# A change to a kernel

A Trainium2 kernel in Tile. Each change is traced through the code before it is run; then its result is given, and at the end why.

## The inputs

From the reference program:

~~~python
D_MODEL = 1024
BATCH = 1
SEQ = 512
DEPTH = 2
N_MIXERS = 2
SSM_GROUP = 16
SSM_GROUPS = D_MODEL // SSM_GROUP
SSM_STATE = 64
CONV_WIDTH = 3
FFN_HIDDEN = ((8 * D_MODEL + 3 * 256 - 1) // (3 * 256)) * 256
N_SSM_LAYERS = (DEPTH + 1) // 2
N_CONV_LAYERS = DEPTH // 2
RMS_EPS = 1e-6
DT_MIN = 1e-3
DT_MAX = 1e-1
kernel_name = "hybrid_s5_shortconv_adaln"
_drawn_inputs = setup_inputs
def setup_inputs(seed: int = 0) -> dict:
    key = jax.random.key(seed)
    ks = jax.random.split(key, 24)
    D, G, P, H, F = D_MODEL, SSM_GROUPS, SSM_STATE, SSM_GROUP, FFN_HIDDEN
    nrm = jax.random.normal
    x = nrm(ks[0], (BATCH, SEQ, D), jnp.float32)
    c = nrm(ks[1], (BATCH, D), jnp.float32)
    norm1_g = 1.0 + 0.02 * nrm(ks[2], (DEPTH, D), jnp.float32)
    norm2_g = 1.0 + 0.02 * nrm(ks[3], (DEPTH, D), jnp.float32)
    w_ada = 0.5 * D ** -0.5 * nrm(ks[4], (DEPTH, D, 6 * D), jnp.float32)
    b_ada = 0.01 * nrm(ks[5], (DEPTH, 6 * D), jnp.float32)
    n_idx = jnp.arange(P, dtype=jnp.float32)
    ssm_a_re = -0.5 + 0.01 * nrm(ks[6], (N_SSM_LAYERS, G, P), jnp.float32)
    ssm_a_im = math.pi * n_idx + 0.01 * nrm(ks[7], (N_SSM_LAYERS, G, P), jnp.float32)
    ssm_log_step = jax.random.uniform(ks[8], (N_SSM_LAYERS, G), jnp.float32,
                                      math.log(DT_MIN), math.log(DT_MAX))
    ssm_b_re = (2 * H) ** -0.5 * nrm(ks[9], (N_SSM_LAYERS, G, P, H), jnp.float32)
    ssm_b_im = (2 * H) ** -0.5 * nrm(ks[10], (N_SSM_LAYERS, G, P, H), jnp.float32)
    ssm_c_re = (2 * P) ** -0.5 * nrm(ks[11], (N_SSM_LAYERS, G, H, P), jnp.float32)
    ssm_c_im = (2 * P) ** -0.5 * nrm(ks[12], (N_SSM_LAYERS, G, H, P), jnp.float32)
    ssm_d = nrm(ks[13], (N_SSM_LAYERS, D), jnp.float32)
    ssm_w_out = D ** -0.5 * nrm(ks[14], (N_SSM_LAYERS, D, 2 * D), jnp.float32)
    conv_w_in = D ** -0.5 * nrm(ks[15], (N_CONV_LAYERS, D, 3 * D), jnp.float32)
    conv_w = CONV_WIDTH ** -0.5 * nrm(ks[16], (N_CONV_LAYERS, CONV_WIDTH, D), jnp.float32)
    conv_w_out = D ** -0.5 * nrm(ks[17], (N_CONV_LAYERS, D, D), jnp.float32)
    w_ffn_in = D ** -0.5 * nrm(ks[18], (DEPTH, D, 2 * F), jnp.float32)
    w_ffn_out = F ** -0.5 * nrm(ks[19], (DEPTH, F, D), jnp.float32)
    final_g = 1.0 + 0.02 * nrm(ks[20], (D,), jnp.float32)
    return {"x": x, "c": c, "norm1_g": norm1_g, "norm2_g": norm2_g,
            "w_ada": w_ada, "b_ada": b_ada,
            "ssm_a_re": ssm_a_re, "ssm_a_im": ssm_a_im, "ssm_log_step": ssm_log_step,
            "ssm_b_re": ssm_b_re, "ssm_b_im": ssm_b_im,
            "ssm_c_re": ssm_c_re, "ssm_c_im": ssm_c_im,
            "ssm_d": ssm_d, "ssm_w_out": ssm_w_out,
            "conv_w_in": conv_w_in, "conv_w": conv_w, "conv_w_out": conv_w_out,
            "w_ffn_in": w_ffn_in, "w_ffn_out": w_ffn_out, "final_g": final_g}
def setup_inputs(seed=0):
    import zlib
    import numpy as np
    out = dict(_drawn_inputs(seed))
    spreads = {}
    factors = {'norm1_g': 4.748,
     'norm2_g': 6.627,
     'b_ada': 3.072,
     'ssm_a_re': 64.0,
     'ssm_a_im': 51.432,
     'ssm_log_step': 58.864,
     'ssm_b_re': 64.0,
     'ssm_b_im': 64.0,
     'ssm_c_re': 64.0,
     'ssm_c_im': 64.0,
     'final_g': 8.783}
    for name, (base, spread) in spreads.items():
        noise = np.random.default_rng([zlib.crc32(name.encode()), seed]).standard_normal(out[name].shape)
        drawn = base * np.exp(spread * noise) if base else spread * noise
        out[name] = __import__('jax').numpy.asarray(drawn.astype(out[name].dtype))
    for name, factor in factors.items():
        out[name] = (out[name] * factor).astype(out[name].dtype)
    return out
~~~

## The kernel

This version passes the check below. Parts that the changes do not touch are left out, as marked.

~~~python
import math
from contextlib import ExitStack
import concourse.bass as bass
import concourse.tile as tile
from concourse import mybir
from concourse._compat import with_exitstack
F32 = mybir.dt.float32
F32R = mybir.dt.float32r
I32 = mybir.dt.int32
AF = mybir.ActivationFunctionType
ALU = mybir.AluOpType
AX = mybir.AxisListType
PSUM = bass.MemoryType.PSUM
P = 128
D = 1024
T = 512
TH = T // 2
KD = D // P
F = 2816
FP = F // 256
CH = 8
NC = T // CH
EPS = 1e-6
# ... lines 24 to 35 left out
def common(tc, ctx):
# ... lines 37 to 39 left out
    e.V, e.A, e.G, e.PE, e.SP = nc.vector, nc.scalar, nc.gpsimd, nc.tensor, nc.sync
    e.cst = ctx.enter_context(tc.tile_pool(name="cst", bufs=1))
    e.wp = ctx.enter_context(tc.tile_pool(name="wp", bufs=5))
    e.bp = ctx.enter_context(tc.tile_pool(name="bp", bufs=6))
    e.pp = ctx.enter_context(tc.tile_pool(name="pp", bufs=8, space=PSUM))
    def ps(name):
        return e.pp.tile([P, 512], F32, tag="p", name=name)
    def big(name, dt=F32, pool=None):
        return (pool or e.bp).tile([P, 4096], dt, tag="big", name=name)
    def slot(shape, name, dt=F32):
        e.nslot += 1
        return e.wp.tile(shape, dt, tag=("hi", "lo")[e.nslot % 2], name=name)
    def raw(shape, name):
        return e.wp.tile(shape, F32, tag="raw", bufs=Weights.RAW, name=name)
    e.nslot, e.raw = 0, raw
    def tt(out, a, b, op, eng=None):
        (eng or e.V).tensor_tensor(out=out, in0=a, in1=b, op=op)
    e.ps, e.big, e.slot, e.tt = ps, big, slot, tt
    e.mul = lambda o, a, b, eng=None: tt(o, a, b, ALU.mult, eng)
    e.add = lambda o, a, b, eng=None: tt(o, a, b, ALU.add, eng)
    e.sub = lambda o, a, b, eng=None: tt(o, a, b, ALU.subtract, eng)
    e.stt = lambda o, a, s, b, op0, op1: e.V.scalar_tensor_tensor(out=o, in0=a, scalar=s, in1=b, op0=op0, op1=op1)
    e.ts = lambda o, a, s1, s2, op0, op1: e.V.tensor_scalar(out=o, in0=a, scalar1=s1, scalar2=s2, op0=op0, op1=op1)
    e.mm = lambda o, l, r, start, stop: e.PE.matmul(out=o, lhsT=l, rhs=r, start=start, stop=stop)
    e.tr = lambda o, i, idn: e.PE.transpose(out=o, in_=i, identity=idn)
    e.cp = lambda o, i: e.A.activation(out=o, in_=i, func=AF.Copy)
    e.vcp = lambda o, i: e.V.tensor_copy(out=o, in_=i)
    e.ident = e.cst.tile([P, P], F32, name="ident")
    e.ones1 = e.cst.tile([P, 2], F32, name="ones1")
    e.xT = e.cst.tile([P, KD, T], F32, name="xT")
    e.cvec = e.cst.tile([P, KD], F32, name="cvec")
    e.vec1 = e.cst.tile([P, 128], F32, name="vec1")
    e.vec2 = e.cst.tile([P, 40], F32, name="vec2")
    e.nst = e.cst.tile([P, 3, 8], F32, name="nst")
    return e
class Weights:
# ... lines 76 to 78 left out
        self.e, self.src, self.raw, self.t, self.nd, self.np, self.pos = e, [], {}, {}, 0, 0, 0
    def add(self, w, n0, k0, k1):
        self.src.append(w[k0 * P:k1 * P, n0:n0 + 256])
    def dma(self, i):
        while self.nd <= min(i, len(self.src) - 1):
            ap = self.src[self.nd]
            t = self.e.wp.tile([P, ap.shape[0] // P, 256], F32, tag="raw", bufs=self.RAW, name=f"wr{self.nd}")
            self.e.SP.dma_start(out=t, in_=ap.rearrange("(k p) n -> p k n", p=P))
            self.raw[self.nd] = t
            self.nd += 1
    def prep(self, i):
        e = self.e
        while self.np <= min(i, len(self.src) - 1):
            self.dma(self.np)
            r = self.raw.pop(self.np)
            pool = self.wx if self.wx and self.np % (self.BUF + self.EXTRA) < self.EXTRA else e.wp
            hi = pool.tile(list(r.shape), F32R, tag="hi", name=f"wh{self.np}")
            lo = pool.tile(list(r.shape), F32R, tag="lo", name=f"wl{self.np}")
            e.cp(hi, r)
            e.sub(lo, r, f32(hi))
# ... lines 99 to 101 left out
    def get(self, n):
        self.prep(self.pos + self.BUF + (self.EXTRA if self.wx else 0) - 1)
        r = [self.t.pop(self.pos + i) for i in range(n)]
        self.pos += n
        return r
class Ada:
# ... lines 108 to 111 left out
    def step(self, n=1):
        e = self.e
        self.finish()
        for _ in range(n):
            if not self.todo:
                return
            i, m, k = self.todo.pop(0)
            if k == 0:
                self.buf = e.big(f"ada{i}{m}").rearrange("p (s n) -> p s n", s=4)
            acc, r = self.buf[:, 0], self.buf[:, 1 + k % 3]
            e.SP.dma_start(out=r, in_=e.w_ada[i, k * P:(k + 1) * P, m * D:(m + 1) * D])
            if k == 0:
                e.V.tensor_scalar_mul(out=acc, in0=r, scalar1=e.cvec[:, 0:1])
            else:
                e.stt(acc, r, e.cvec[:, k:k + 1], acc, ALU.mult, ALU.add)
            if k == KD - 1:
                self.fin.append((i, m, acc))
                return
    def finish(self):
        e = self.e
        while self.fin:
            i, m, acc = self.fin.pop(0)
            ps = e.ps(f"adaps{i}{m}")
            for o in range(KD):
                e.mm(ps[:, o:o + 1], acc[:, o * P:(o + 1) * P], e.ones1[:, 0:1], True, True)
            v, b0 = e.mods[(i, m)], e.VB[(i, m)]
            e.add(v, ps[:, 0:KD], e.vec1[:, b0:b0 + KD])
# ... lines 139 to 152 stand in the diff
                 ssm_a_re, ssm_a_im, ssm_log_step, ssm_b_re, ssm_b_im, ssm_c_re, ssm_c_im,
                 ssm_d, ssm_w_out, conv_w_in, conv_w, conv_w_out,
                 w_ffn_in, w_ffn_out, final_g, out):
    e = common(tc, ctx)
    nc = tc.nc
    V, A, PE, SP = e.V, e.A, e.PE, e.SP
    e.w_ada = w_ada
    e.args = dict(x=x, c=c, norm1_g=norm1_g, norm2_g=norm2_g, w_ada=w_ada, b_ada=b_ada, a_re=ssm_a_re[0],
                  a_im=ssm_a_im[0], ls=ssm_log_step[0], b=(ssm_b_re[0], ssm_b_im[0]), c_=(ssm_c_re[0], ssm_c_im[0]),
                  d=ssm_d[0], conv_w=conv_w, final_g=final_g)
    e.VB = {(0, 2): 0, (0, 3): 8, (0, 4): 16, (0, 5): 24}
# ... lines 164 to 172 left out
    for kh in range(2):
        for h in range(2):
            ws.add(wo, h * D, kh * 4, kh * 4 + 4)
    for o in range(1, PAIRS):
        for kh in range(2):
            for h in range(2):
                ws.add(wo, h * D + o * 256, kh * 4, kh * 4 + 4)
# ... lines 180 to 192 left out
    for o in range(PAIRS):
        for kh in range(2):
            for s in (1, 2):
                ws.add(conv_w_in[0], s * D + o * 256, kh * 4, kh * 4 + 4)
# ... lines 197 to 202 left out
    SL = (slice(0, T), slice(0, TH), slice(TH, T))
    def width(s):
        return T if s == 0 else TH
    def acc3(ps, w, kk, n0, r, start, stop):
        wh, wl = w[0][:, kk, n0:n0 + P], w[1][:, kk, n0:n0 + P]
        e.mm(ps, wh, r[0], start, False)
        e.mm(ps, wl, r[0], False, False)
        e.mm(ps, wh, r[1], False, stop)
    def group(units, nk, rhs, s, tiles=None, kouter=False, hook=None, first=True, last=True):
# ... lines 212 to 214 left out
        ks = [(u, kk) for u in range(len(units[0])) for kk in range(units[0][u][0].shape[1])]
# ... lines 216 to 235 left out
    with tc.manual_schedule():
        yrhs = lambda k, s: (ssm.yT[k // 4][:, 0, k % 4, SL[s]], ssm.yT[k // 4][:, 1, k % 4, SL[s]])
        ssm = Ssm(e)
        def first(kh, tiles=None):
            u = getu(2, 1, True)
            return group(u, 1, lambda k, s: yrhs(4 * kh + k, s), 0, tiles=tiles, kouter=True, first=kh == 0, last=kh == 1)
        yT, tiles = ssm.run(group, getu, first)
# ... lines 243 to 256 left out
        class Norm:
            def __init__(self, s, gs, sh, hi, lo):
                self.s, self.gs, self.sh, self.hi, self.lo = s, gs, sh, hi, lo
            def sums(self):
                self.ps = e.ps("ssq")
                o = (self.s - 1) * TH
                for b in range(2):
                    e.mm(self.ps[:, b:b + 1], accs[:, o + b * P:o + b * P + P], e.ones1[:, 0:1], True, True)
                self.y = rsqrt_small(e, 2, self.ps[:, 0:2], 1.0 / D)
# ... lines 266 to 276 left out
        def transition(tail, fix, gs, sh, first):
# ... lines 278 to 280 left out
            n1, n2 = Norm(1, gs, sh, hi, lo), Norm(2, gs, sh, hi, lo)
# ... lines 282 to 306 left out
        class Ffn:
            def __init__(self, i):
                self.i, self.hid, self.units = i, {}, None
            def evac(self, f, tiles, s):
                g0, g1, u0, u1 = tiles
# ... lines 312 to 322 left out
            def first(self, s, rhs, hook):
                if self.units is None:
                    self.units = getu(2, 2, True)
                tiles = group(self.units, 2, rhs, s, kouter=True, hook=hook)
                self.evac(0, tiles, s)
# ... lines 328 to 373 left out
        st = {}
        def glu_tail(s, hook, tiles=None):
# ... lines 376 to 382 left out
        hi, lo, rhs = transition(glu_tail, glu_fix, mods[(0, 4)], mods[(0, 3)], f0.first)
# ... lines 384 to 420 left out
        hi, lo, rhs = transition(f0.tail, f0.fix, mods[(1, 1)], mods[(1, 0)], conv_first)
# ... lines 422 to 432 left out
        def conv_fix(j, tiles, s, k=None):
# ... lines 434 to 444 left out
        def conv_tail(s, hook, tiles=None):
            if s == 1:
                st["u"] = getu(2, 2, False)
            return group(st["u"], 2, zrhs, s, tiles=tiles, hook=hook)
        f1 = Ffn(1)
        hi, lo, rhs = transition(conv_tail, conv_fix, mods[(1, 4)], mods[(1, 3)], f1.first)
        f1.body(rhs, 0)
        ov = out[0].rearrange("(c j) d -> j c d", j=CH)
        xg = {s: e.big(f"xg{s}").rearrange("p (k t) -> p k t", k=KD) for s in (1, 2)}
# ... lines 454 to 456 left out
        def fin_scale(k, s):
            A.activation(out=xg[s][:, k, 0:TH], in_=xT[:, k, SL[s]], func=AF.Copy, scale=e.vec2[:, 24 + k:25 + k])
        def fin_out(n, s):
            for b in range(2):
                yo = e.slot([P, D], "yo")
                for h in range(2):
                    ps = e.ps("yt")
                    for q in range(4):
                        e.tr(ps[:, q * P:(q + 1) * P], xg[s][:, 4 * h + q, b * P:(b + 1) * P], e.ident)
                    if h == 0:
                        A.activation(out=yo[:, 0:512], in_=ps, func=AF.Copy, scale=n.y[:, b:b + 1])
                    else:
                        V.tensor_scalar_mul(out=yo[:, 512:1024], in0=ps, scalar1=n.y[:, b:b + 1])
                j0 = (s - 1) * 4 + 2 * b
                for jj in range(2):
                    (SP if jj == 0 else A).dma_start(out=ov[j0 + jj], in_=yo[jj * NC:(jj + 1) * NC, :])
        n1, n2 = Norm(1, None, None, None, None), Norm(2, None, None, None, None)
# ... lines 474 to 476 left out
        tiles = f1.tail(1, None)
# ... lines 478 to 480 left out
        def hook(j):
            if j == 0:
                n1.sums()
            fin_fix(j, t2, 2)
            if j == 2:
                fin_out(n1, 1)
        f1.tail(2, hook, t2)
        n2.sums()
        fin_out(n2, 2)
class Ssm:
    def __init__(self, e):
        self.e = e
    def run(self, group, getu, first):
        e = self.e
        with e.tc.tile_pool(name="sp", bufs=1) as sp:
            self.sp = sp
# ... lines 497 to 528 stand in the diff
            self.scan(1)
            e.ws.prep(3)
            st = first(0)
            self.y_inter(1)
        return self.yT, st
    def loads(self):
        e, sp, a = self.e, self.sp, self.e.args
        V, A, G, SP = e.V, e.A, e.G, e.SP
        self.nat = sp.tile([64, 2, 64], F32, name="nat")
        self.ls = sp.tile([64, 1], F32, name="ls")
        self.crow = sp.tile([8, P], F32, name="crow")
        r128 = lambda ap: ap.rearrange("(k p) -> k p", p=P)
        SP.dma_start(out=self.nat[:, 0], in_=a["a_re"])
# ... lines 542 to 547 stand in the diff
        for hf in range(2):
# ... lines 549 to 563 stand in the diff
        G.affine_select(out=e.ident, in_=e.ident, compare_op=ALU.not_equal, fill=1.0, base=0, pattern=[[-1, P]],
                        channel_multiplier=1)
        V.memset(e.ones1, 1.0)
        A.dma_start(out=self.dn[:, 112:128], in_=a["d"].rearrange("(g h) -> g h", h=16))
        self.vr1 = sp.tile([P, P], F32, name="vr1")
        self.vr2 = sp.tile([32, P], F32, name="vr2")
        G.dma_start(out=self.vr2[0:16, :], in_=r128(a["b_ada"][0, 0:2 * D]))
        G.dma_start(out=self.vr2[16:24, :], in_=r128(a["norm1_g"][0]))
        G.dma_start(out=self.vr2[24:32, :], in_=r128(a["final_g"]))
        G.dma_start(out=self.vr1[0:32, :], in_=r128(a["b_ada"][0, 2 * D:]))
        G.dma_start(out=self.vr1[32:80, :], in_=r128(a["b_ada"][1]))
        G.dma_start(out=self.vr1[80:88, :], in_=r128(a["norm1_g"][1]))
        G.dma_start(out=self.vr1[88:104, :], in_=a["norm2_g"].rearrange("i (k p) -> (i k) p", p=P))
        G.dma_start(out=self.vr1[104:128, :], in_=a["conv_w"][0].rearrange("w (k p) -> (w k) p", p=P))
        self.au = [(m, hf, kp) for hf in range(2) for m in (1, 0) for kp in range(4)]
# ... lines 579 to 584 stand in the diff
            m, hf, kp = self.au[self.an]
            t = e.slot([P, 2, 512], f"aw{self.an}")
            c0 = m * D + hf * 512
            e.SP.dma_start(out=t, in_=e.w_ada[0, kp * 256:kp * 256 + 256, c0:c0 + 512].rearrange("(k p) n -> p k n", p=P))
            self.aw[self.an] = t
            self.an += 1
    def consts(self):
        e, sp, V = self.e, self.sp, self.e.V
        idn = e.ident
        self.mask8 = sp.tile([P, 8], F32, name="mask8")
        self.selg = sp.tile([P, 2], F32, name="selg")
        self.s16 = sp.tile([P, 16], F32, name="s16")
        self.s64 = sp.tile([P, 64], F32, name="s64")
        self.selh = sp.tile([P, 8, 16], F32, name="selh")
        self.selc = sp.tile([P, 2, 64], F32, name="selc")
        red = lambda o, i: V.tensor_reduce(out=o, in_=i, axis=AX.X, op=ALU.add)
        red(self.selg, idn.rearrange("p (c b z) -> p c b z", c=2, b=2)[:, :, :, 0])
        red(self.mask8, idn.rearrange("p (g h) -> p g h", h=16))
        red(self.s16, idn.rearrange("p (g h) -> p h g", h=16))
        red(self.s64, idn.rearrange("p (t c) -> p c t", t=2))
        e.vcp(self.selh, self.s16.unsqueeze(1).to_broadcast([P, 8, 16]))
        e.vcp(self.selc, self.s64.unsqueeze(1).to_broadcast([P, 2, 64]))
    def params(self):
        e, sp, V = self.e, self.sp, self.e.V
        mul, add, sub, stt, ts = e.mul, e.add, e.sub, e.stt, e.ts
        ps = e.ps("aps")
        idg = e.ident[0:64, 0:64].rearrange("p (f t g) -> p t f g", f=2, t=2)
        for q in (2, 0, 1):
            for t in range(2):
                lhs = self.ls.to_broadcast([64, 64]) if q == 2 else self.nat[:, q]
                e.mm(ps[t * 64:t * 64 + 64, q * 32:q * 32 + 32], lhs, idg[:, t], True, True)
        pc = e.ps("cps")
        e.tr(pc[:, 0:8], self.crow, e.ident[0:8, 0:8])
        e.A.activation(out=e.cvec, in_=pc[:, 0:8], func=AF.Silu)
        scr = sp.tile([P, 27, 32], F32, name="scr")
        (LR, LI, DT, X1, X2, X3, Y1, Y2, Y3, N1, TH_, RR, ZZ, SN, CS, MG, AR, AI, DEN, QR, QI, T1, T2, T3, T4, T5,
         T6) = (scr[:, i, :] for i in range(27))
        it = sp.tile([P, 2, 32], I32, name="it")
        def expf(out, src, X1, X2, X3, it):
            co = [1.0 / math.factorial(k) for k in range(8)]
            ops = [
                lambda: ts(X1, src, -88.0, 88.0, ALU.max, ALU.min),
                lambda: ts(X3, X1, LOG2E, MAGIC, ALU.mult, ALU.add),
                lambda: V.tensor_scalar_sub(out=X3, in0=X3, scalar1=MAGIC),
                lambda: stt(X2, X3, -LN2_HI, X1, ALU.mult, ALU.add),
                lambda: stt(X2, X3, -LN2_LO, X2, ALU.mult, ALU.add),
                lambda: V.tensor_scalar_mul(out=X1, in0=X2, scalar1=co[7]),
                lambda: ts(it, X3, 127.0, 8388608.0, ALU.add, ALU.mult)]
            for k in range(6, 0, -1):
# ... lines 634 to 644 stand in the diff
               lambda: mul(DEN, LR, LR),
               lambda: mul(T2, LI, LI),
               lambda: None,
               lambda: add(DEN, DEN, T2),
               lambda: None,
               lambda: V.reciprocal(out=DEN, in_=DEN)])
        sc_ = [(-1.0) ** k / math.factorial(2 * k + 1) for k in range(7)]
        cc_ = [(-1.0) ** k / math.factorial(2 * k) for k in range(8)]
        mul(TH_, LI, DT)
        mul(MG, LR, DT)
        ang = [lambda: ts(N1, TH_, INV2PI, MAGIC, ALU.mult, ALU.add),
               lambda: V.tensor_scalar_sub(out=N1, in0=N1, scalar1=MAGIC),
               lambda: stt(RR, N1, -TWO_PI[0], TH_, ALU.mult, ALU.add),
               lambda: stt(RR, N1, -TWO_PI[1], RR, ALU.mult, ALU.add),
               lambda: stt(RR, N1, -TWO_PI[2], RR, ALU.mult, ALU.add),
               lambda: V.tensor_scalar_mul(out=RR, in0=RR, scalar1=0.5),
               lambda: mul(ZZ, RR, RR)]
        n = len(ang)
        sn = [lambda: V.tensor_scalar_mul(out=SN, in0=ZZ, scalar1=sc_[6])]
        cs = [lambda: V.tensor_scalar_mul(out=CS, in0=ZZ, scalar1=cc_[7])]
        for k in range(6, 0, -1):
            if k < 6:
                sn.append(lambda k=k: stt(SN, SN, sc_[k], ZZ, ALU.add, ALU.mult))
            cs.append(lambda k=k: stt(CS, CS, cc_[k], ZZ, ALU.add, ALU.mult))
        sn.append(lambda: stt(SN, SN, 1.0, RR, ALU.add, ALU.mult))
        ex = expf(MG, MG, Y1, Y2, Y3, it[:, 1])
        weave(ang, ex[:n])
        weave(sn, cs, ex[n:])
        pw = self.pw = sp.tile([P, 2, 8, 32], F32, name="pw")
        AR, AI = pw[:, 0, 7, :], pw[:, 1, 7, :]
        weave([lambda: stt(T4, CS, 1.0, SN, ALU.add, ALU.mult), lambda: stt(AI, T4, 2.0, MG, ALU.mult, ALU.mult)],
              [lambda: mul(T1, SN, SN), lambda: ts(T1, T1, -2.0, 1.0, ALU.mult, ALU.add), lambda: mul(AR, T1, MG)])
        self.ptmp = sp.tile([P, 2, 4, 32], F32, name="ptmp")
        def cm(n, k):
            d, s = slice(8 - k - n, 8 - k), slice(8 - n, 8)
            br = pw[:, 0, 8 - k:9 - k, :].to_broadcast([P, n, 32])
            bi = pw[:, 1, 8 - k:9 - k, :].to_broadcast([P, n, 32])
            t0, t1 = self.ptmp[:, 0, 0:n, :], self.ptmp[:, 1, 0:n, :]
            return [lambda: mul(t0, pw[:, 1, s, :], bi),
                    lambda: mul(t1, pw[:, 1, s, :], br),
                    lambda: mul(pw[:, 0, d, :], pw[:, 0, s, :], br),
                    lambda: mul(pw[:, 1, d, :], pw[:, 0, s, :], bi),
                    lambda: sub(pw[:, 0, d, :], pw[:, 0, d, :], t0),
                    lambda: add(pw[:, 1, d, :], pw[:, 1, d, :], t1)]
        qs = [lambda: V.tensor_scalar_sub(out=T1, in0=AR, scalar1=1.0),
              lambda: mul(T3, AI, LI),
              lambda: mul(T5, AI, LR),
              lambda: mul(T2, T1, LR),
              lambda: mul(T6, T1, LI),
              lambda: add(T2, T2, T3),
              lambda: sub(T5, T5, T6),
              lambda: mul(QR, T2, DEN),
              lambda: mul(QI, T5, DEN)]
# ... lines 698 to 704 stand in the diff
        bps = [e.ps("bps0"), e.ps("bps1")]
        bn = self.bnat.rearrange("p r t q h -> p r (t q) h")
        for r in range(2):
            for h in range(16):
                e.tr(bps[r][:, h * 32:h * 32 + 32], bn[0:32, r, :, h], idn[0:32, 0:32])
        bt = [b.rearrange("p (h g) -> p g h", g=32) for b in bps]
# ... lines 711 to 717 stand in the diff
        mul(tmp[:, 1], qi, bt[0])
        sub(self.bs[:, 0], self.bs[:, 0], tmp[:, 0])
        mul(self.bs[:, 1], qr, bt[1])
        add(self.bs[:, 1], self.bs[:, 1], tmp[:, 1])
        for op in self.cm(4, 4):
# ... lines 723 to 728 stand in the diff
                for b in range(2):
                    for t in range(2):
                        e.mm(cps[r][t * 64:t * 64 + 64, (f * 2 + b) * P:(f * 2 + b) * P + P],
                             self.cnat[:, r, f * 4 + t * 2 + b], idn, True, True)
        ct = e.slot([P, 1024], "ct").rearrange("p (r g h) -> p r g h", r=2, h=16)
        self.ct = ct
        self.ctb = [e.raw([P, 32, 2, 16], f"ctb{r}") for r in range(2)]
        for r in range(2):
            s = 1.0 if r == 0 else -1.0
            e.G.memset(self.ctb[r], 0.0)
            src = cps[r].rearrange("p (g h) -> p g h", h=16)
            e.A.activation(out=ct[:, r], in_=src, func=AF.Copy, scale=s)
            for t in range(2):
                q = slice(t * 64, t * 64 + 64)
                e.A.activation(out=self.ctb[r][q, :, t, :], in_=src[q], func=AF.Copy, scale=s)
        ps = e.ps("dps")
        e.tr(ps[:, 0:64], self.dn, idn[0:64, 0:64])
        e.tr(ps[:, 64:96], self.vr2, idn[0:32, 0:32])
        e.tr(ps[:, 128:256], self.vr1, idn)
        self.dcol = sp.tile([P, 64], F32, name="dcol")
# ... lines 749 to 755 stand in the diff
        pr, pi = self.pw[:, 0, 0, :], self.pw[:, 1, 0, :]
        T1, T2 = self.scr[:, 24, :], self.scr[:, 25, :]
        for lv in range(4):
            h = lambda z: z.rearrange("p (f g) -> p f g", f=2)
            cl = self.co[:, lv].rearrange("p f r s g -> p r s f g")
            e.cp(cl[:, 0, 0], h(pr))
            e.A.activation(out=cl[:, 0, 1], in_=h(pi), func=AF.Copy, scale=-1.0)
            e.cp(cl[:, 1, 0], h(pi))
            e.cp(cl[:, 1, 1], h(pr))
            if lv < 3:
                nr, ni = self.scr[:, 2 * lv, :], self.scr[:, 2 * lv + 1, :]
                e.mul(T1, pr, pr)
                e.mul(T2, pi, pi)
                e.stt(ni, pr, 2.0, pi, ALU.mult, ALU.mult)
                e.sub(nr, T1, T2)
                pr, pi = nr, ni
# ... lines 772 to 807 stand in the diff
            for q in range(2):
                for jq in range(2):
                    ps = e.ps("xtp")
                    for j in range(4):
# ... lines 812 to 831 stand in the diff
        e.cp(ge, self.gps[s])
        ps = e.ps("gcol")
        for z in range(2):
            for o in range(4):
                c0 = z * 256 + (o % 2) * P
                e.mm(ps[:, z * 4 + o:z * 4 + o + 1], ge[:, c0:c0 + P], self.selg[:, o // 2:o // 2 + 1], True, True)
        return ps
    def gemv_fin(self, hf):
        e = self.e
        ps = self.gemv_cols(hf)
        gm = self.sp.tile([P, 2, 4], F32, tag="gm", bufs=2, name="gm")
        e.add(gm[:, 0], ps[:, 0:4], e.vec2[:, 8 + hf * 4:12 + hf * 4])
        e.add(gm[:, 1], ps[:, 4:8], e.vec2[:, hf * 4:hf * 4 + 4])
        e.stt(gm[:, 0], gm[:, 0], 1.0, e.vec2[:, 16 + hf * 4:20 + hf * 4], ALU.add, ALU.mult)
        gx = self.sp.tile([P, 8, 8], F32, tag="gx", bufs=2, name="gx")
        e.mul(gx, gm.rearrange("p v k -> p (v k)").unsqueeze(2).to_broadcast([P, 8, 8]),
              self.mask8.unsqueeze(1).to_broadcast([P, 8, 8]))
        ps = e.ps("gup")
        e.mm(ps[:, 0:64], self.selh.rearrange("p j h -> p (j h)"), gx.rearrange("p a b -> p (a b)"), True, True)
        e.vcp(self.gu[:, hf].rearrange("p v g -> p (v g)"), ps[:, 0:64])
    def gemv_gate(self):
        e = self.e
        ps = self.gemv_cols(2)
# ... lines 855 to 895 stand in the diff
        self.w3[hf] = t
        sh = [P, 8, 8, 16]
        for r in range(2):
            for g0 in range(0, 16, 8):
                gs = slice(hf * 16 + g0, hf * 16 + g0 + 8)
                pr, pi = (self.pw[:, z, :, gs].rearrange("p j g -> p g j").unsqueeze(3).to_broadcast(sh) for z in range(2))
                m0, m1 = (self.ct[:, z, gs, :].unsqueeze(2).to_broadcast(sh) for z in (r, 1 - r))
                q = self.sp.tile([P, 1024], F32, tag="w3t", bufs=1, name="w3t").rearrange("p (g j h) -> p g j h", g=8, j=8)
                d = t[:, r, g0:g0 + 8]
                e.mul(q, pi, m1, e.G)
                e.mul(d, pr, m0, e.G)
                (e.add if r == 0 else e.sub)(d, d, q, e.G)
    def build_w1(self, hf):
        e = self.e
        t = e.big(f"w1{hf}", pool=self.sp if hf else None).rearrange("p (r g q) -> p r g q", g=16, r=2)
        self.w1[hf] = t
        for r in (0, 1):
            for g in range(0, 16, 4):
                ps = e.ps("w1p")
                for b in range(4):
# ... lines 916 to 923 stand in the diff
                gp = b * 4 + i
                for r in range(2):
                    for tq in range(2):
                        o = (r * 4 + i) * 64
                        e.mm(ps[tq * 64:tq * 64 + 64, o:o + 64], self.w1[hf][:, r, gp, tq * 64:tq * 64 + 64],
                             self.u[:, hf, tq * 16 + gp, :], True, True)
            src = ps.rearrange("p (r i c) -> p c r i", r=2, i=4)
            e.cp(t[:, 1:, :, b * 4:b * 4 + 4], src[:, 0:NC - 1])
    def krev(self, hf):
        e = self.e
        pk = e.ps("krp")
        for b in range(4):
            for i in range(4):
                gp = b * 4 + i
                for r in range(2):
# ... lines 939 to 947 stand in the diff
        pt = e.ps("krt")
        for b in range(4):
            e.tr(pt[:, b * P:b * P + P], ks[:, b * P:b * P + P], e.ident)
        e.add(kr, kr, pt.rearrange("p (b i t h) -> p t b i h", b=4, i=4, t=2))
        krf = kr.rearrange("p t b i h -> p (t b i) h")
        w = e.big(f"w2{hf}").rearrange("p (j g h) -> p j g h", j=CH, h=16)
        self.w2[hf] = w
        e.G.memset(w, 0.0)
        for j in range(CH):
            n = 16 * (j + 1)
            e.A.dma_start(out=w[0:n, CH - 1 - j], in_=krf[P - n:P])
    def y_intra(self, hf):
        e = self.e
        self.yp[hf] = []
        for b in range(4):
            ps = e.ps("yps")
            self.yp[hf].append(ps)
            for i in range(4):
                for t in range(2):
                    g = t * 16 + b * 4 + i
                    e.mm(ps[t * 64:t * 64 + 64, i * P:i * P + P], self.u[:, hf, g, :], self.w2[hf][:, :, g, :],
                         i == 0, False)
    def scan(self, hf):
        e = self.e
        X = self.sx[:, hf]
        if hf == 0:
            cf = e.ps("scc")[:, 0:256].rearrange("p (l r x) -> p l r x", l=4, r=2)
            e.vcp(cf, self.co[:, :, hf].rearrange("p l r s g -> p l r (s g)"))
        else:
            cf = self.co[:, :, hf].rearrange("p l r s g -> p l r (s g)")
        def step(src, dst, n, lv):
            for a in range(0, n, 8):
                b = min(n, a + 8)
                m = b - a
                if hf == 0:
                    q = e.ps("scq")[:, 0:64 * m]
                else:
                    q = e.slot([P, 512], "scq")[:, 0:64 * m]
                q = q.rearrange("p (n r x) -> p n r x", n=m, r=2)
                e.mul(q, src[:, a:b].rearrange("p n r g -> p n (r g)").unsqueeze(2).to_broadcast([P, m, 2, 32]),
                      cf[:, lv].unsqueeze(1).to_broadcast([P, m, 2, 32]))
                q2 = q.rearrange("p n r (s g) -> p n r s g", s=2)
                for s in range(2):
                    e.add(dst[:, a:b], dst[:, a:b], q2[:, :, :, s, :])
        for lv in range(3):
            s = 1 << lv
            n = (NC - 1) // (2 * s)
            step(X[:, s:2 * s * n:2 * s], X[:, 2 * s:2 * s * n + 1:2 * s], n, lv)
        for i in range(8, NC - 8, 8):
            step(X[:, i:i + 1], X[:, i + 8:i + 9], 1, 3)
        for lv in (2, 1, 0):
            s = 1 << lv
            n = NC // (2 * s) - 1
            step(X[:, 2 * s:2 * s * n + 1:2 * s], X[:, 3 * s:2 * s * n + s + 1:2 * s], n, lv)
# ... lines 1002 to 1004 left out
        self.yT[hf] = y2
# ... lines 1006 to 1033 left out
def kernel(**inputs):
# ... lines 1035 to 1041 left out
    for name in _INS:
        a = _np.ascontiguousarray(inputs[name])
        arrays[f"in_{name}_dram"] = a
        args.append(nc.dram_tensor(f"in_{name}_dram", a.shape, _mybir.dt.from_np(a.dtype), kind="ExternalInput").ap())
    for i, (shape, dtype) in enumerate(_OUTS):
        dt = _mybir.dt.from_np(_np.dtype(dtype))
        args.append(nc.dram_tensor(f"out_{i}_dram", shape, dt, kind="ExternalOutput").ap())
# ... lines 1049 to 1053 left out
~~~

## The check

Each version is built for the chip and then run in the instruction-level simulator with its race detector on. The run must end, and the outputs must be finite and agree with the reference within bounds. A version can fail by a data race, a semaphore race, a deadlock, NaN or inf, wrong values, a read of memory that it has not written, or a refusal by the build. The simulator fills memory that was never written with NaN and refuses most reads of bytes that still belong to an earlier tile. Tile gives a tile its slot at its first write; tiles of one tag take their slots in the order in which the code first writes them, while other ready work may be reordered; a deadlock over slots is found when the kernel is built.

## Change 1, to the kernel above

~~~diff
--- before.py
+++ after.py
@@ -139,14 +139,23 @@
             if m in (1, 4):
                 g0 = e.VN1 if m == 1 else e.VN2[i]
                 e.stt(v, v, 1.0, e.vec1[:, g0:g0 + KD], ALU.add, ALU.mult)
+def weave(*chains):
+    for i in range(max(map(len, chains))):
+        for c in chains:
+            if i < len(c):
+                c[i]()
+def rsqrt_ops(e, n, src, scale):
+    v, y, t = e.nst[:, 0, 0:n], e.nst[:, 1, 0:n], e.nst[:, 2, 0:n]
+    ops = [lambda: e.ts(v, src, scale, EPS, ALU.mult, ALU.add),
+           lambda: e.ts(y.bitcast(I32), v.bitcast(I32), -0.5, float(0x5F3759DF), ALU.mult, ALU.add)]
+    for _ in range(3):
+        ops += [lambda: e.mul(t, y, y),
+                lambda: e.stt(t, t, -0.5, v, ALU.mult, ALU.mult),
+                lambda: e.stt(y, t, 1.5, y, ALU.add, ALU.mult)]
+    return y, ops
 def rsqrt_small(e, n, src, scale):
-    v, y, t = e.nst[:, 0, 0:n], e.nst[:, 1, 0:n], e.nst[:, 2, 0:n]
-    e.ts(v, src, scale, EPS, ALU.mult, ALU.add)
-    e.ts(y.bitcast(I32), v.bitcast(I32), -0.5, float(0x5F3759DF), ALU.mult, ALU.add)
-    for _ in range(3):
-        e.mul(t, y, y)
-        e.stt(t, t, -0.5, v, ALU.mult, ALU.mult)
-        e.stt(y, t, 1.5, y, ALU.add, ALU.mult)
+    y, ops = rsqrt_ops(e, n, src, scale)
+    weave(ops)
     return y
 @with_exitstack
 def hybrid_trunk(ctx: ExitStack, tc, x, c, norm1_g, norm2_g, w_ada, b_ada,
@@ -497,32 +506,38 @@
             self.loads()
             self.consts()
             self.params()
-            self.matrices_in()
             self.squares()
-            self.build_v(0)
-            self.transitions()
-            self.stats()
-            self.gemv_mm(0)
+            self.b_in()
+            weave(self.stats(), self.v_ops(0, 0, None))
+            self.v_ops(0, 1, e.G, True)
+            self.hrows()
+            self.gemv_mm(0, 0, 4)
+            self.c_in()
+            self.gemv_mm(0, 4, 8)
             self.rows_t(0)
+            self.rows_t(1)
             self.gemv_fin(0)
+            self.v_ops(1, 0, None, True)
             self.umod(0)
             self.build_w1(0)
+            self.v_ops(1, 1, None, True)
+            self.build_w3(0)
             self.build_s(0)
-            self.build_v(1)
-            self.gemv_mm(1)
-            self.rows_t(1)
+            self.transitions()
+            self.gemv_mm(1, 0, 8)
             self.gemv_fin(1)
             self.umod(1)
+            self.x_t()
             self.krev(0)
-            self.x_t()
             self.build_w1(1)
+            self.scan(0)
             self.build_s(1)
             self.krev(1)
-            self.gemv_mm(2)
+            self.build_w3(1)
+            self.gemv_mm(2, 0, 8)
             self.gemv_gate()
+            self.y_intra(0)
             e.ws.dma(2)
-            self.y_intra(0)
-            self.scan(0)
             e.ws.prep(1)
             self.y_inter(0)
             self.y_intra(1)
@@ -542,6 +557,12 @@
         SP.dma_start(out=self.nat[:, 1], in_=a["a_im"])
         A.dma_start(out=self.ls, in_=a["ls"].unsqueeze(1))
         A.dma_start(out=self.crow, in_=r128(a["c"][0]))
+        bnat = e.big("bnat").rearrange("p (r t q h) -> p r t q h", r=2, t=2, h=16)
+        self.bnat = bnat
+        for r in range(2):
+            for hf in range(2):
+                SP.dma_start(out=bnat[hf * 16:hf * 16 + 16, r],
+                             in_=a["b"][r][hf * 32:hf * 32 + 32].rearrange("(t g) p h -> g t p h", t=2))
         xtok = e.big("xtok", pool=sp).rearrange("p (f j d) -> p f j d", f=2, j=CH)
         self.xtok = xtok
         xs = a["x"][0].rearrange("(c j) d -> c j d", j=CH)
@@ -549,15 +570,6 @@
             for t in range(2):
                 b = hf * 2 + t
                 SP.dma_start(out=xtok[t * 64:t * 64 + 64, hf], in_=xs[:, :, b * 256:b * 256 + 256])
-        bnat = e.big("bnat").rearrange("p (r t q h) -> p r t q h", r=2, t=2, h=16)
-        self.bnat = bnat
-        for r in range(2):
-            for hf in range(2):
-                SP.dma_start(out=bnat[hf * 16:hf * 16 + 16, r],
-                             in_=a["b"][r][hf * 32:hf * 32 + 32].rearrange("(t g) p h -> g t p h", t=2))
-        self.cnat = e.slot([P, 1024], "cnat").rearrange("p (r b q) -> p r b q", r=2, b=8)
-        for r in range(2):
-            A.dma_start(out=self.cnat[:, r], in_=a["c_"][r].rearrange("(b e) h p -> (e h) b p", e=8))
         self.dn = sp.tile([64, P], F32, name="dn")
         V.memset(self.dn, 0.0)
         G.memset(e.ident, 0.0)
@@ -579,6 +591,9 @@
         self.au += [(2, hf, kp) for hf in range(2) for kp in range(4)]
         self.aw, self.an = {}, 0
         self.aload(7)
+        self.cnat = e.slot([P, 1024], "cnat").rearrange("p (r b q) -> p r b q", r=2, b=8)
+        for r in range(2):
+            SP.dma_start(out=self.cnat[:, r], in_=a["c_"][r].rearrange("(b e) h p -> (e h) b p", e=8))
     def aload(self, i):
         e = self.e
         while self.an <= min(i, len(self.au) - 1):
@@ -634,11 +649,6 @@
                 ops.append(lambda k=k: stt(X1, X1, co[k], X2, ALU.add, ALU.mult))
             ops.append(lambda: stt(out, X1, 1.0, it.bitcast(F32), ALU.add, ALU.mult))
             return ops
-        def weave(*chains):
-            for i in range(max(map(len, chains))):
-                for c in chains:
-                    if i < len(c):
-                        c[i]()
         weave(expf(DT, ps[:, 64:96], X1, X2, X3, it[:, 0]),
               [lambda: V.tensor_scalar_min(out=LR, in0=ps[:, 0:32], scalar1=-1e-4),
                lambda: e.vcp(LI, ps[:, 32:64]),
@@ -698,7 +708,7 @@
         weave(qs, cm(1, 1) + cm(2, 2))
         self.q = (QR, QI)
         self.scr, self.cm = scr, cm
-    def matrices_in(self):
+    def b_in(self):
         e, sp, V = self.e, self.sp, self.e.V
         mul, add, sub = e.mul, e.add, e.sub
         idn = e.ident
@@ -711,7 +721,7 @@
         bbs = [e.ps("bb0"), e.ps("bb1")]
         self.bb = [b.rearrange("p (g h) -> p g h", h=16) for b in bbs]
         self.bs = e.raw([P, 2, 32, 16], "bs")
-        tmp = e.slot([P, 2, 32, 16], "bbt")
+        tmp = sp.tile([P, 1024], F32, tag="w3t", bufs=1, name="bbt").rearrange("p (r g h) -> p r g h", r=2, h=16)
         qr, qi = (q.unsqueeze(2).to_broadcast([P, 32, 16]) for q in self.q)
         mul(tmp[:, 0], qi, bt[1])
         mul(self.bs[:, 0], qr, bt[0])
@@ -723,6 +733,13 @@
             op()
         for r in range(2):
             e.cp(self.bb[r], self.bs[:, r])
+        self.v, self.w1, self.w2, self.w3, self.yp, self.yT, self.gps = {}, {}, {}, {}, {}, {}, {}
+        for hf in range(2):
+            self.v[hf] = e.big(f"v{hf}").rearrange("p (r g j h) -> p r g j h", r=2, g=16, j=8)
+            for r in range(2):
+                e.cp(self.v[hf][:, r, :, 7, :], self.bs[:, r, hf * 16:hf * 16 + 16, :])
+    def c_in(self):
+        e, sp, idn = self.e, self.sp, self.e.ident
         cps = [e.ps("ctp0"), e.ps("ctp1")]
         for r in range(2):
             for f in range(2):
@@ -749,7 +766,6 @@
         e.cp(self.dcol, ps[:, 0:64])
         e.cp(e.vec2[:, 0:32], ps[:, 64:96])
         e.cp(e.vec1, ps[:, 128:256])
-        self.v, self.w1, self.w2, self.w3, self.yp, self.yT, self.gps = {}, {}, {}, {}, {}, {}, {}
     def transitions(self):
         e, sp, V = self.e, self.sp, self.e.V
         self.co = sp.tile([P, 4, 2, 2, 2, 16], F32, name="co")
@@ -772,36 +788,40 @@
     def squares(self):
         e, sp, A = self.e, self.sp, self.e.A
         self.ssq = sp.tile([P, 2, CH], F32, name="ssq")
-        junk = e.slot([P, 256], "junk")
+        junk = sp.tile([P, 256], F32, name="junk")
         for hf in range(2):
             for j in range(CH):
                 A.activation(out=junk, in_=self.xtok[:, hf, j, :], func=AF.Square, accum_out=self.ssq[:, hf, j:j + 1])
     def stats(self):
-        e, sp, A = self.e, self.sp, self.e.A
-        s8 = sp.tile([P, CH], F32, name="s8")
-        e.add(s8, self.ssq[:, 0], self.ssq[:, 1])
+        e = self.e
+        s8 = self.sp.tile([P, CH], F32, name="s8")
         ps = e.ps("sps")
-        e.mm(ps[:, 0:CH], self.selc.rearrange("p t c -> p (t c)"), s8, True, True)
-        rst = rsqrt_small(e, CH, ps[:, 0:CH], 1.0 / D)
+        self.rst, ops = rsqrt_ops(e, CH, ps[:, 0:CH], 1.0 / D)
+        def sums():
+            e.add(s8, self.ssq[:, 0], self.ssq[:, 1])
+            e.mm(ps[:, 0:CH], self.selc.rearrange("p t c -> p (t c)"), s8, True, True)
+        return [sums] + ops
+    def hrows(self):
+        e, A = self.e, self.e.A
         self.hrow = e.big("hrow").rearrange("p (f g j h) -> p f g j h", f=2, g=16, j=CH)
         for hf in range(2):
             for j in range(CH):
                 A.activation(out=self.hrow[:, hf, :, j, :], in_=self.xtok[:, hf, j, :].rearrange("p (g h) -> p g h", h=16),
-                             func=AF.Copy, scale=rst[:, j:j + 1])
+                             func=AF.Copy, scale=self.rst[:, j:j + 1])
         self.u = e.big("u").rearrange("p (f g c) -> p f g c", f=2, c=NC)
-        self.sx = e.big("sx").rearrange("p (f c r g) -> p f c r g", f=2, c=NC, r=2)
-        self.gu = sp.tile([P, 2, 2, 32], F32, name="gu")
+        self.gu = self.sp.tile([P, 2, 2, 32], F32, name="gu")
     def rows_t(self, hf):
         e = self.e
-        self.up = [[], []]
         for b in range(2):
-            for t in range(2):
-                self.up[t].append(e.ps("up"))
+            up = [e.ps("up0"), e.ps("up1")]
             for g in range(8):
                 for t in range(2):
                     q = slice(t * 64, t * 64 + 64)
-                    e.tr(self.up[t][b][:, g * 64:g * 64 + 64],
-                         self.hrow[q, hf, b * 8 + g].rearrange("p j h -> p (j h)"), e.ident[q, q])
+                    e.tr(up[t][:, g * 64:g * 64 + 64], self.hrow[q, hf, b * 8 + g].rearrange("p j h -> p (j h)"),
+                         e.ident[q, q])
+            for t in range(2):
+                g0 = t * 16 + b * 8
+                e.cp(self.u[:, hf, g0:g0 + 8].rearrange("p g c -> p (g c)"), up[t])
     def x_t(self):
         e = self.e
         for hf in range(2):
@@ -812,20 +832,21 @@
                         e.tr(ps[:, j * P:j * P + P], self.xtok[:, hf, jq * 4 + j, q * P:q * P + P], e.ident)
                     dst = e.xT[:, hf * 4 + q:hf * 4 + q + 3:2, jq * 256:jq * 256 + 256]
                     e.cp(dst.rearrange("p t (j c) -> p t j c", c=NC), ps.rearrange("p (j t c) -> p t j c", j=4, t=2))
-    def gemv_mm(self, s):
-        e = self.e
-        ps = self.gps[s] = e.ps(f"gmv{s}")
-        for z in range(2):
-            for kp in range(4):
-                i = s * 8 + z * 4 + kp
-                self.aload(i + 7)
-                w = self.aw.pop(i)
-                for ch in range(2):
-                    for kk in range(2):
-                        q = (2 * ch + kk) * 32
-                        k = 2 * kp + kk
-                        e.mm(ps[q:q + 32, z * 256:z * 256 + 256], e.cvec[:, k:k + 1].to_broadcast([P, 32]),
-                             w[:, kk, ch * 256:ch * 256 + 256], kp == 0, kp == 3)
+    def gemv_mm(self, s, n0, n1):
+        e = self.e
+        if n0 == 0:
+            self.gps[s] = e.ps(f"gmv{s}")
+        ps = self.gps[s]
+        for n in range(n0, n1):
+            z, kp = n // 4, n % 4
+            w = self.aw.pop(s * 8 + n)
+            for ch in range(2):
+                for kk in range(2):
+                    q = (2 * ch + kk) * 32
+                    k = 2 * kp + kk
+                    e.mm(ps[q:q + 32, z * 256:z * 256 + 256], e.cvec[:, k:k + 1].to_broadcast([P, 32]),
+                         w[:, kk, ch * 256:ch * 256 + 256], kp == 0, kp == 3)
+            self.aload(s * 8 + n + 8)
     def gemv_cols(self, s):
         e = self.e
         ge = self.sp.tile([P, 512], F32, tag="ge", bufs=1, name="ge")
@@ -855,41 +876,33 @@
         e.add(e.mods[(0, 2)], ps[:, 0:KD], e.vec1[:, 0:KD])
     def umod(self, hf):
         e, u, gu = self.e, self.u, self.gu
-        for b in range(2):
-            for i in range(8):
-                for t in range(2):
-                    g = t * 16 + b * 8 + i
-                    s, o = gu[:, hf, 0, g:g + 1], gu[:, hf, 1, g:g + 1]
-                    src = self.up[t][b][:, i * 64:i * 64 + 64]
-                    if (i + t) % 2 == 0:
-                        e.A.activation(out=u[:, hf, g, :], in_=src, func=AF.Identity, scale=s, bias=o)
-                    else:
-                        e.ts(u[:, hf, g, :], src, s, o, ALU.mult, ALU.add)
-    def build_v(self, hf):
-        e = self.e
-        t = e.big(f"v{hf}").rearrange("p (r g j h) -> p r g j h", r=2, g=16, j=8)
-        self.v[hf] = t
-        for r in range(2):
-            e.cp(t[:, r, :, 7, :], self.bs[:, r, hf * 16:hf * 16 + 16, :])
+        for g in range(32):
+            s, o = gu[:, hf, 0, g:g + 1], gu[:, hf, 1, g:g + 1]
+            if g % 2 == 0:
+                e.A.activation(out=u[:, hf, g, :], in_=u[:, hf, g, :], func=AF.Identity, scale=s, bias=o)
+            else:
+                e.ts(u[:, hf, g, :], u[:, hf, g, :], s, o, ALU.mult, ALU.add)
+    def v_ops(self, hf, r, E, now=False):
+        e = self.e
         sh = [P, 4, 7, 16]
-        pool = hf == 0
-        for r in ((1, 0) if pool else (0, 1)):
-            on = pool and r == 1
-            for g0 in range(0, 16, 4):
-                gs = slice(hf * 16 + g0, hf * 16 + g0 + 4)
-                pr, pi = (self.pw[:, z, 1:8, gs].rearrange("p j g -> p g j").unsqueeze(3).to_broadcast(sh) for z in range(2))
-                bb = (self.bs[:, 0], self.bs[:, 1]) if on else self.bb
-                m0, m1 = (bb[z][:, gs, :].unsqueeze(2).to_broadcast(sh) for z in (r, 1 - r))
-                if on:
-                    q = self.sp.tile([P, 1024], F32, tag="w3t", bufs=1, name="w3t")[:, 0:448].rearrange("p (g j h) -> p g j h", g=4, j=7)
-                else:
-                    q = e.ps("vq")[:, 0:448].rearrange("p (g j h) -> p g j h", g=4, j=7)
-                d = t[:, r, g0:g0 + 4, 0:7, :]
-                E = e.G if on else None
-                e.mul(q, pi, m1, E)
-                e.mul(d, pr, m0, E)
-                (e.sub if r == 0 else e.add)(d, d, q, E)
-        self.build_w3(hf)
+        ops = []
+        def block(g0):
+            gs = slice(hf * 16 + g0, hf * 16 + g0 + 4)
+            pr, pi = (self.pw[:, z, 1:8, gs].rearrange("p j g -> p g j").unsqueeze(3).to_broadcast(sh) for z in range(2))
+            bb = (self.bs[:, 0], self.bs[:, 1]) if E else self.bb
+            m0, m1 = (bb[z][:, gs, :].unsqueeze(2).to_broadcast(sh) for z in (r, 1 - r))
+            d = self.v[hf][:, r, g0:g0 + 4, 0:7, :]
+            st = {}
+            def first():
+                q = self.sp.tile([P, 1024], F32, tag="w3t", bufs=1, name="vq") if E else e.ps("vq")
+                st["q"] = q[:, 0:448].rearrange("p (g j h) -> p g j h", g=4, j=7)
+                e.mul(st["q"], pi, m1, E)
+            return [first, lambda: e.mul(d, pr, m0, E), lambda: (e.sub if r == 0 else e.add)(d, d, st["q"], E)]
+        for g0 in range(0, 16, 4):
+            ops += block(g0)
+        if now:
+            weave(ops)
+        return ops
     def build_w3(self, hf):
         e = self.e
         t = e.big(f"w3{hf}").rearrange("p (r g j h) -> p r g j h", r=2, g=16, j=8)
@@ -916,8 +929,11 @@
                     e.tr(ps[:, b * P:b * P + P], self.v[hf][:, r, g + b].rearrange("p j h -> p (j h)"), e.ident)
                 e.cp(t[:, r, g:g + 4].rearrange("p g q -> p (g q)"), ps)
     def build_s(self, hf):
-        e, t = self.e, self.sx[:, hf]
-        e.V.memset(t[:, 0], 0.0)
+        e = self.e
+        if hf == 0:
+            self.sx = e.big("sx").rearrange("p (f c r g) -> p f c r g", f=2, c=NC, r=2)
+            e.V.memset(self.sx[:, :, 0], 0.0)
+        t = self.sx[:, hf]
         for b in range(4):
             ps = e.ps("sps")
             for i in range(4):
@@ -939,9 +955,9 @@
                     e.mm(pk[i * 32:i * 32 + 32, b * P:b * P + P],
                          self.ctb[r][:, hf * 16 + gp].rearrange("p t h -> p (t h)"),
                          self.v[hf][:, r, gp].rearrange("p j h -> p (j h)"), r == 0, r == 1)
-        ks = e.slot([P, 512], "ks")
+        ks = self.sp.tile([P, 512], F32, tag="ks", bufs=1, name="ks")
         e.cp(ks, pk)
-        kr = e.slot([P, 2, 4, 4, 16], "kr")
+        kr = self.sp.tile([P, 2, 4, 4, 16], F32, tag="kr", bufs=1, name="kr")
         e.mul(kr.rearrange("p t b i h -> p (t b i) h"),
               self.dcol[:, hf * 32:hf * 32 + 32].unsqueeze(2).to_broadcast([P, 32, 16]),
               e.ident[:, 112:128].unsqueeze(1).to_broadcast([P, 32, 16]), e.G)
~~~

### Trace

1. The diff, hunk by hunk.
- `weave` becomes a module function. `rsqrt_ops` returns closures over `e.nst`, and `rsqrt_small` runs them.
- `run`: the order changes. `b_in`/`c_in` replace `matrices_in`, `v_ops` replaces `build_v`, and `hrows` is split from `stats`. `gemv_mm` takes a range, and `scan(0)` and `build_w3` are placed explicitly.
- `loads`: bnat comes before xtok. cnat follows `aload(7)` and moves to the SP queue.
- `b_in`: bbt moves to sp tag `w3t`. v0 and v1 are first written here.
- `squares`: junk moves to sp. `stats` returns a chain.
- `rows_t` evacuates to `u`; `umod` works in place.
- `gemv_mm` loads after its matmuls.
- `build_s` creates sx and clears column 0 for both halves.
- `krev`: ks and kr move to sp.

2. Closures. Do the three Newton rounds bind a changing name? They use only `v`, `y`, `t`, `e`, so they do not. `weave(ops)` with one chain runs in list order, giving the same 11 operations as before. In `v_ops`, `block(g0)` has its own `gs`, `pr`, `pi`, `m0`, `m1`, `d` and `st`. The generators are unpacked immediately, and `first` fills `st["q"]` before the third closure reads it. The signs match the old code: r=0 subtracts and r=1 adds.

3. The weave of stats with `v_ops(0, 0, None)`. Trip 0 does the add and matmul into "sps", then the first vq multiply. Trip 1 reads `ps[:, 0:CH]`, which `sums` has written. `s8` comes from `self.ssq`, written in `squares()`, and `selc` comes from `consts`. `self.rst` is a view of `e.nst[:, 1]`. The next printed use of nst is in `Norm.sums`, long after `hrows` has read it.

4. Names before use. `self.v`…`self.gps` are set in `b_in`, ahead of `v_ops` and `gemv_mm`. `c_in` uses `e`, `sp` and `idn`, all bound on its first line, and its printed body names neither V nor mul. `vec2`, read by `gemv_fin(0)`, is written by `e.cp(e.vec2[:, 0:32], ps[:, 64:96])` in `c_in`, which comes earlier. `self.ct` exists before `build_w3(0)`, and `dcol` before `krev(0)`. `self.co` is written in `transitions()`, now after `build_s(0)` but still ahead of `scan(0)`. `transitions` writes scr rows 0 to 5, 24 and 25. `b_in` consumed QR and QI (rows 19, 20) earlier. `pw` entries 0 to 3 come from `cm(4, 4)` in `b_in`, before any `v_ops`.

5. hi/lo slots, 5 each. With nslot=1, `("hi","lo")[1]` gives lo. aw0,2,4,6 take lo and aw1,3,5,7 take hi. cnat is ninth, so lo now holds 5. In `gemv_mm(0, 0, 4)`: aw8 takes the fifth hi; aw9 (lo) needs aw0, already multiplied; aw10 (hi) needs aw1; aw11 (lo) needs aw2. ct is number 14, hi, and takes aw3's slot, read on the trip just before. Does this close a cycle if cnat stays? cnat is read in `c_in` before ct is first written, and ahead of aw12, the next tile of its tag. Then n=4..7 give aw12 lo, aw13 hi, aw14 lo, aw15 hi, each after aw4, aw5, aw6, aw7 respectively. hi is then aw8, aw10, ct, aw13, aw15.

6. Middle and last trips. `gemv_mm(1, 0, 8)`: n=0 loads aw16 into lo (9, 11, 12, 14, 16). n=1 loads aw17 into hi over aw8, n=2 aw18 over aw9, n=3 aw19 over aw10, n=4 aw20 over aw11, n=5 aw21 over aw13, n=6 aw22 over aw12 and n=7 aw23 over aw15. All are released by earlier matmuls. hi is full with ct, 17, 19, 21, 23. Does anything ask for hi before it drains? ks and kr no longer do, and `scan(0)` uses PSUM. `gemv_mm(2, 0, 8)` loads nothing, as `self.au` has 24 entries. `ws.prep(1)` follows both it and `build_w3(1)`, the last reader of ct. No cycle is found.

7. Big slots, 6 in bp. bnat, v0, v1, hrow, u, w10 make six. w30 takes bnat's slot, whose last reads are the transposes in `b_in`. sx takes hrow's, last read in `rows_t(1)`. w20 takes w10's, after `build_s(0)`. w21 takes v0's, since `krev(0)` multiplied from v0 before. w31 takes v1's, whose last reader is `krev(1)`; that step precedes `build_w3(1)`. The set is then u, w30, sx, w20, w21, w31: exactly six. w11 uses the sp "big" slot of xtok, and `x_t()` precedes `build_w1(1)`.

8. PSUM, 8 slots. bb0 and bb1 live until `v_ops(1, 1)`. During `c_in` the set is bb0, bb1, gmv0, ctp0, ctp1, dps: six. `rows_t` holds bb0, bb1, gmv0, up0, up1, which is five against the old four held `up` tiles. `scan(0)` holds scc and a scq, with nothing else long-lived. gmv2 is consumed by `gemv_gate()` before the four yps tiles. No overfull point appears.

9. Accumulation. Splitting `gemv_mm` at n=4 puts z=0 (kp 0..3) wholly before z=1. `kp == 0` at z=1 clears bits for that bank and quadrant, but z=0's sum has ended and its data stays, as the Trainium skill's PSUM page says. The `c_in` matmuls between use other banks. The two up tiles keep the two row halves of the array in separate banks.

10. `w3t`, bufs=1. bbt's last read is the VectorE `add`, then come the Pool vq blocks of `v_ops(0, 1, e.G, True)`, then the w3 products. These are sequential tiles and Tile supplies the releases. `E=e.G` picks `self.bs`, an SBUF tile, so Pool never touches PSUM. With E None, each VectorE operation has at most one PSUM input.

11. `rows_t` writes all of `u[:, hf]`: g0 = t*16 + b*8 covers 0, 8, 16, 24. `umod` then runs g=0..31 in place with equal access patterns, using Identity and `ts` with the same s and o as before. Could partial overlap bite? Input and output match exactly.

12. sx. `self.sx[:, :, 0]` clears f=0 and f=1 at c=0, and each `build_s` writes `t[:, 1:]`. `scan(0)` touches only `self.sx[:, 0]`, so its placement before `build_s(1)` loses nothing. Sizes are 2·64·2·16 = 4096.

13. Space. New sp bytes: junk 1024, ks 2048, kr 2048, in all 5120. Printed sp tiles come to about 41920, cst 17728, hi/lo 40960, bp 98304: 198912, plus hidden tiles and RAW·4096. With RAW=3 that is 211200 against about 212,800, so it is tight. RAW stands in a left-out line, and `e.ws.dma(2)` loading entries 0 to 2 fits three. The printed lines do not decide this, so it remains the main open risk.

14. Weighing. No certain fault appears in order, slots, banks or arithmetic. The riskiest new access is the in-place `umod` on `u`, closed by the full evacuation `e.cp(self.u[:, hf, g0:g0 + 8]...)` in `rows_t`. The forecast is a pass, with an SBUF refusal as the nearest alternative.

Verdict before the run: it passes the check (chance of passing: 80 in 100).

### Result

The version passed the check.

## Why change 1 passed

A near version deadlocked:

~~~text
DeadlockException: Deadlock detected!
Tile kr_997 (needed by I-998, InstTensorTensor from kernel.py::56) is waiting for a slot of tag 'hi' of pool 'wp' (bufs=5); all of that tag's slots are held by aw17_824, aw19_836, aw21_848, aw23_860, ct_437.
Tile wr1_1371 (needed by I-1372, InstDMACopy from kernel.py::86) is waiting for a slot of tag 'raw' of pool 'wp' (bufs=3); all of that tag's slots are held by ctb0_438, ctb1_439, wr0_1369.
Tile w1p_1058 (needed by I-1059, InstMatmult from kernel.py::64) is waiting for a slot of tag 'p' of pool 'pp' (bufs=8); all of that tag's slots are held by krt_999, w1p_1016, w1p_1022, w1p_1028, w1p_1034, w1p_1040, w1p_1046, w1p_1052.
[cut]
~~~

From that version to this one:

~~~diff
--- before.py
+++ after.py
@@ -956,7 +956,7 @@
                          self.ctb[r][:, hf * 16 + gp].rearrange("p t h -> p (t h)"),
                          self.v[hf][:, r, gp].rearrange("p j h -> p (j h)"), r == 0, r == 1)
-        ks = e.slot([P, 512], "ks")
+        ks = self.sp.tile([P, 512], F32, tag="ks", bufs=1, name="ks")
         e.cp(ks, pk)
-        kr = e.slot([P, 2, 4, 4, 16], "kr")
+        kr = self.sp.tile([P, 2, 4, 4, 16], F32, tag="kr", bufs=1, name="kr")
         e.mul(kr.rearrange("p t b i h -> p (t b i) h"),
               self.dcol[:, hf * 32:hf * 32 + 32].unsqueeze(2).to_broadcast([P, 32, 16]),
~~~

The place most likely to break is `krev(0)`. By then `gemv_mm(1, 0, 8)` has prefetched up to aw23 through `self.aload(s * 8 + n + 8)`, and the five `hi` slots hold ct, aw17, aw19, aw21 and aw23. None can free yet. The aw tiles wait for `gemv_mm(2, 0, 8)` and ct for `build_w3(1)`, and both stand after `krev(0)`.

In the near version kr came from `e.slot`. It was the 28th slot call, so its tag was `hi`, and the message names exactly those five holders. The message also shows krt and seven w1p tiles filling PSUM tag `p`. The likely link is that krt waits for the add that needs kr, while the w1p copies sit on ScalarE behind the w2 DMAs that read kr. TensorE then never reaches the matmuls that free the aw tiles. The `raw` wait for wr1 likely follows, since ctb0 and ctb1 are read again in `krev(1)`.

`kr = self.sp.tile([P, 2, 4, 4, 16], F32, tag="kr", bufs=1, name="kr")` takes kr out of that pool, and ks likewise. The rule, from the code and the message, is that a tile must not need a slot whose holders are released only by later work stuck behind it.

The kernel before the change also took kr from `e.slot`. There `build_v(1)` ran `build_w3(1)` before `krev(0)`, so ct was finished, and `self.aload(i + 7)` stopped at aw22.

On a chip. No chip run of this version is shown, and a pass in the simulator leaves that open.

The trace in hindsight. The forecast was right. Step 6 decided it: its `hi` set, "full with ct, 17, 19, 21, 23", equals the message's holders, and "ks and kr no longer do" names the line that matters. It did not spell out the cycle those tiles would have formed.

Recounted: 24 entries in `self.au`, 11 rsqrt operations, 5120 new bytes, and 211200 against about 212,800, leaving about 1,600 before the hidden tiles.

Step 13 rested on a left-out line for RAW. The message prints bufs=3 for `raw`, and the pass settles that this version fits. The "hidden tiles" it mentions stay unprinted.

To carry over. When a change deepens a prefetch or moves a tile's last reader later, list the holders of each shared tag at every later allocation. Where they fill the tag, check that at least one holder's release does not stand behind that allocation.
